# A change to a kernel

A Trainium2 kernel in raw Bass. Each change is traced through the code before it is run; then its result is given, and at the end why.

## The inputs

From the reference program:

~~~python
D_MODEL = 1024
BATCH = 1
SEQ = 512
DEPTH = 2
GRID_W = 64
CTX_LEN = 256
EPS = 1e-6
F_MIN = 1e-6
A_HEAD_DIM = 128
A_HEADS = D_MODEL // (2 * A_HEAD_DIM)
A_WIDTH = A_HEADS * A_HEAD_DIM
HGRN_CHUNK = 64
B_GROUPS = 4
B_WIDTH = D_MODEL - A_WIDTH
B_GROUP_DIM = B_WIDTH // B_GROUPS
B_CHUNK = 128
EV_IN = 5 * A_WIDTH + 2 * B_WIDTH
C_WIDTH = D_MODEL // 4
C_GROUPS = 4
C_GROUP_DIM = C_WIDTH // C_GROUPS
MLA_V_DIM = 128
MLA_HEADS = (D_MODEL - C_WIDTH) // MLA_V_DIM
MLA_NOPE = 128
MLA_ROPE = 64
MLA_QK = MLA_NOPE + MLA_ROPE
Q_LORA = 384
KV_LORA = 256
OD_IN = C_WIDTH + Q_LORA + KV_LORA + MLA_ROPE
ROPE_THETA = 10000.0
ATTN_BLOCK = 128
D_FF = 2816
CONV_W = 3
HEAD_DIM = 64
MIX_WIDTH = D_MODEL
A_HEADS_2 = MIX_WIDTH // 2 // HEAD_DIM
A_PATTERNS = ((128, 1), (512, 4), (2048, 16))
B_HEADS = MIX_WIDTH // 2 // (2 * HEAD_DIM)
C_HEADS = MIX_WIDTH // HEAD_DIM
C_KV_HEADS = C_HEADS // 4
C_HALF_WINDOW = 128
Q_BLOCK = 128
A_WIDTH_2 = A_HEADS_2 * HEAD_DIM
def setup_inputs(seed=0):
    out = dict(first_inputs(seed))
    for name, value in second_inputs(seed + 1).items():
        if name != "x":
            out[name + "_2"] = value
    return out
def setup_inputs(seed=0):
    import zlib
    import numpy as np
    out = dict(_drawn_inputs(seed))
    spreads = {}
    factors = {'ctx': 6.542,
     'norm_mix_w': 7.765,
     'norm_ffn_w': 6.514,
     'ev_onorm_w': 8.0,
     'ev_vnorm_w': 8.0,
     'ev_bs': 3.59,
     'od_qa_norm_w': 8.0,
     'od_w_qb': 2.852,
     'od_kva_norm_w': 8.0,
     'od_q_norm_w': 8.0,
     'od_k_norm_w': 8.0,
     'ffn_conv_b': 8.0,
     'ada_b_2': 4.487,
     'norm_g_2': 5.438,
     'diff_lq1_2': 8.0,
     'diff_lk1_2': 8.0,
     'diff_lq2_2': 8.0,
     'diff_lk2_2': 8.0,
     'diff_subln_g_2': 8.0,
     'c_sink_2': 5.434}
    for name, (base, spread) in spreads.items():
        noise = np.random.default_rng([zlib.crc32(name.encode()), seed]).standard_normal(out[name].shape)
        drawn = base * np.exp(spread * noise) if base else spread * noise
        out[name] = jnp.asarray(drawn.astype(out[name].dtype))
    for name, factor in factors.items():
        out[name] = (out[name] * factor).astype(out[name].dtype)
    return out
~~~

## The kernel

This version passes the check below. Parts that the changes do not touch are left out, as marked.

~~~python
from contextlib import ExitStack
import itertools
import numpy as np
import concourse.bass as bass
from concourse import mybir
F32 = mybir.dt.float32
F32R = mybir.dt.float32r
U32 = mybir.dt.uint32
ALU = mybir.AluOpType
ACT = mybir.ActivationFunctionType
AX = mybir.AxisListType
P = 128
D = 1024
KT = D // P
S = 512
CTX = 256
T = S + CTX
SEGS = [(0, S), (S, CTX)]
FF = 2816
FT = FF // P
EPS = 1e-6
F_MIN = 1e-6
HEADS_M = 6
NSLOT = 3
SLOT = 2 * D
NSQ = 4
# ... lines 27 to 29 left out
LQ, LK, LD = NL, NL + 1, NL + 2
LAM_INIT = 0.8 - 0.6
# ... lines 32 to 38 stand in the diff
def offsets(table):
    at, out = 0, {}
    for name, n in table.items():
        out[name] = (at, at + n)
        at += n
# ... lines 44 to 55 stand in the diff
)
SPLIT_BEFORE, _n = {}, 0
for _name, (_k, _) in SPLIT.items():
# ... lines 59 to 61 left out
B5 = tuple(range(5))
V_RUNS = dict(
    win0=((6, 2, 4, 256, 12, 6),), win1=((6, 2, 4, 256, 12, 6),), wmlp=((2, 2, 4, 256, 4, 6), (4, 2, 4, 256, 7, 6)),
    winE=((8, 4, 2, 512, 8, 4), (20, 4, 2, 512, 20, 4)), winC=((10, 2, 4, 256, 10, 4),),
)
LAST_SUM = dict(
    win0=lambda k: 2 * k + 1 if k < 6 else 14 + 2 * (k - 7), win1=lambda k: 2 * k + 1 if k < 6 else 14 + 2 * (k - 7),
    wmlp=lambda k: (1, 3, 6, 6, 9, 9, 11, 13)[k], wout0=lambda k: 2 * k + 1, winM=lambda k: k if k < 5 else 2 * k - 4, qb=lambda k: k, kvb=lambda k: 7 * (k // 2) + (6 if k % 2 else 3),
# ... lines 70 to 77 stand in the diff
    fa=(4, (0, 1, 2, 3)), ropeq=(3, (0, 1, 2)), fb=(2, (3, 4)),
    mS=(24, (0, 2)), mT=(24, (4,)), mV=(6, (6,)), mL=(6, (7,)), woutM=(8, B8),
    n3=(2, (6, 7)), n3d=(2, (4, 5)), up1=(44, (0, 1, 2, 3)), down1=(8, B8),
# ... lines 81 to 87 left out
    for name, row in table.items():
# ... lines 89 to 94 left out
def bank_use(stage, k, loops=0):
# ... lines 96 to 112 left out
U_HALF = S // 2 + 2
# ... lines 114 to 118 left out
class Step:
    def __init__(self, eng, sem):
        self.eng, self.sem, self.n = eng, sem, 0
    def mark(self, ins):
        self.n += 1
        ins.then_inc(self.sem, 1)
        return self.n
    def link(self, ins):
        self.eng.wait_ge(self.sem, self.mark(ins))
    def settle(self):
        if self.n:
            self.eng.wait_ge(self.sem, self.n)
# ... lines 131 to 137 left out
def two_blocks(nc, dram, out):
    with ExitStack() as ctx:
        def sb(name, *shape):
            return ctx.enter_context(nc.sbuf_tensor(name, [P, *shape], F32))
        def sem(name):
            return ctx.enter_context(nc.semaphore(name))
        ps = ctx.enter_context(nc.psum_tensor("ps", [P, 8, 512], F32))
        const, vecs = sb("const", CONST_N), sb("vecs", VECS_N)
# ... lines 146 to 148 left out
        mod = sb("mod", 2, 48, 2)
        mod2 = sb("mod2", 2, 24)
        gain = sb("gain", 4, KT, 2)
        gain2 = sb("gain2", 2, KT)
        cs = sb("cs", KT, 40)
# ... lines 154 to 156 left out
        SQ = sb("SQ", NSQ, S)
        RS = sb("RS", 2, RS_COLS)
        def rounded(name, *shape):
            return ctx.enter_context(nc.sbuf_tensor(name, [P, *shape], F32R))[:]
# ... lines 161 to 164 left out
        ARENA = 27292
# ... lines 166 to 201 left out
        arena = sb("arena", ARENA)
# ... lines 203 to 207 left out
        def C(name):
            a, b = CONST_AT[name]
            return const[:, a:b]
        def V(name, k=None):
            a, b = VECS_AT[name]
            return vecs[:, a:b] if k is None else vecs[:, a + k:a + k + 1]
# ... lines 214 to 235 left out
        masks = C("masks").rearrange("p (l n) -> p l n", n=P)
# ... lines 237 to 242 left out
        cs_ready = sem("cs_ready")
# ... lines 244 to 251 left out
        u_hi, u_lo, u_row = sem("u_hi"), sem("u_lo"), sem("u_row")
        ada_early = [sem(f"ada_early{u}") for u in range(2 * FIRST_MODS)]
# ... lines 254 to 259 stand in the diff
        v_spent, half_spent = sem("v_spent"), sem("half_spent")
        y_first = sem("y_first")
# ... lines 262 to 266 left out
        def open_bank(eng, stage, k, loops=0):
# ... lines 268 to 273 left out
        def await_sums(eng, stage, k, loops=0):
            b, used = bank_use(stage, k, loops)
            eng.wait_ge(bank_full[b], used + 1)
            return ps[:, b, :]
        def taken(ins, stage, k):
            ins.then_inc(bank_free[bank_use(stage, k)[0]], 1)
        def await_taken(eng, stage, k, loops=0):
            b, used = bank_use(stage, k, loops)
            eng.wait_ge(bank_free[b], used + 1)
        def await_all_taken(eng, stage, n=None):
# ... lines 284 to 286 left out
        def split_use(stage, k, pairs=0):
            n = SPLIT_BEFORE[stage] + k
            return n % 2, pairs + n // 2
        def load_split(eng, stage, k, row, pairs=0):
            p, used = split_use(stage, k, pairs)
            if not (isinstance(used, int) and used == 0):
                eng.wait_ge(raw_spent[p], used)
            L = SPLIT[stage][1]
            eng.dma_start(RAW[p][:, 0:L], dram[stage][row]).then_inc(raw_full[p], 16)
# ... lines 296 to 306 left out
        def v_chunk(stage, k):
            unended = 0
            for x, runs in V_RUNS.items():
                for run in runs:
                    first, n = run[0:2]
# ... lines 312 to 315 left out
        def await_spent(eng, stage, k, pairs=None):
# ... lines 317 to 320 left out
            elif stage[:4] == "down":
# ... lines 322 to 324 left out
                else:
                    p = split_use(stage, k)[0]
                    eng.wait_ge(down_spent[p], down_uses(stage, x, (0 if pairs is None else pairs) + c // 2))
# ... lines 328 to 333 left out
        def split_hi(stage, k, pairs=0, spent=None):
# ... lines 335 to 341 left out
            nc.scalar.activation(WH[p][:, 0:L], RAW[p][:, 0:L], ACT.Copy).then_inc(w_hi, 1)
        def split_lo(stage, k, pairs=0):
            p, _ = split_use(stage, k, pairs)
# ... lines 345 to 350 left out
        def await_parts(eng, stage, k, pairs=0):
# ... lines 352 to 392 left out
        def mean_sum(stage, b):
            return ("nqkM", b) if stage == "nqk" else (stage, batches(stage)[b][0] + b)
        def spread_sum(stage, k):
            return (stage, k) if stage == "nqk" else (stage, k + batch_of(stage, k) + 1)
        def last_square(stage, k, j):
            last = k == batches(stage)[batch_of(stage, k)][-1] and j == len(ITEMS[stage][k][0]) - 1
# ... lines 399 to 432 left out
        def mean(pe, stage, k, some=None):
# ... lines 434 to 502 left out
        def scale_tile(stage, k, j, tick=None):
# ... lines 504 to 527 left out
        def shift_high(stage, k, between=None):
# ... lines 529 to 587 left out
        def unscaled_sums(pe, norm, x, between):
# ... lines 589 to 591 left out
            for k in range(KT):
# ... lines 593 to 595 left out
                for j, (w, u) in enumerate(((wh, uh), (wh, ul), (wl, uh))):
                    begin, end = k == 0 and j == 0, k == KT - 1 and j == 2
                    second = nc.tensor.matmul(banks[0][:, 0:S // 2], w[:, cols], u[:, k, 1, 0:S // 2], start=begin, stop=end)
                    first = nc.tensor.matmul(banks[1][:, 0:U_HALF], w[:, cols], u[:, k, 0, :], start=begin, stop=end)
# ... lines 600 to 648 left out
        def split_features(pe, stage, c, sums, g, kt, width, src, segs, ready=None, loops=0, pairs=0):
# ... lines 650 to 734 left out
        def part_high(x, s, some=range(KT)):
            for k in some:
                nc.scalar.activation(in_part(x, s, k, 0), H[s][:, k, :], ACT.Copy).then_inc(part_hi, 1)
# ... lines 738 to 741 left out
                    nc.gpsimd.tensor_tensor(in_part(x, s, k, 1), H[s][:, k, :], in_part(x, s, k, 0).bitcast(F32),
                                            ALU.subtract).then_inc(part_lo, 1)
# ... lines 744 to 749 stand in the diff
            (2, 3, 2, P), (3, 2, 2), (3, 2, 2, P), at=4 * T)
        A_k, A_b = (A_k0, A_k1), (A_b0, A_b1)
# ... lines 752 to 766 left out
        hg_acc = sem("hg_acc")
# ... lines 768 to 771 left out
        mlp_u = sem("mlp_u")
        mlp_tab = sem("mlp_tab")
# ... lines 774 to 796 stand in the diff
        def wk(w, a):
            return WK[:, w, a, :, :, :].rearrange("p h c n -> p h (c n)")
# ... lines 799 to 847 left out
        NM, LSUM, LINV, SKX = carve((2, 4, 2), (2, 4, 2), (2, 4, 2), (2, 4, 2), at=ARENA - 4 * P)
# ... lines 849 to 889 left out
        def await_values(eng, kind, u):
            p, i = divmod(u, 4)
            if i == 3:
                await_sums(eng, kind + "V", p)
# ... lines 894 to 902 left out
        ITEMS = dict(
            n0=modulated(0, 0, (0, 1), "n0"), ro0=readout_items(0), ro1=readout_items(1), n1=modulated(0, 1, (0, 1), "n1"),
# ... lines 905 to 935 left out
        def _(sp):
            sp.dma_start(vecs[:, :], dram["vecs"]).then_inc(const_in, 16)
            sp.dma_start(const[:, :], dram["const"]).then_inc(const_in, 16)
            sp.dma_start(XL, dram["xl"]).then_inc(x_in, 16)
            sp.dma_start(XC, dram["xc"]).then_inc(x_in, 16)
            for u in range(2 * FIRST_MODS):
                sp.dma_start(ADA_EARLY[:, u, :, :], dram["ada"][u]).then_inc(ada_early[u], 16)
            def load_mods(chunks):
                for v in chunks:
                    if v >= ADA_SLOTS:
                        g, half = divmod(2 * FIRST_MODS + v - ADA_SLOTS, 2)
                        sp.wait_ge(ada_sums if half else ada_half, g + 1)
                    sp.dma_start(ADA[v % ADA_SLOTS], dram["ada"][2 * FIRST_MODS + v]).then_inc(ada_full[v % ADA_SLOTS], 16)
            for k in range(4):
                load_split(sp, "win0", k, k)
            for k in range(2):
                await_taken(sp, *spread_sum("n0", k))
# ... lines 953 to 957 left out
            await_sums(sp, "win0", 18)
# ... lines 959 to 966 left out
            await_sums(sp, "win1", 18)
            load_mods(range(2 * ROUND_MODS, 2 * ROUND_MODS + 2))
            load_mods(range(2 * ROUND_MODS + 4, 4 * ROUND_MODS))
            for k in range(2, 4):
                load_split(sp, "wmlp", k, k)
            sp.wait_ge(ada_sums, len(MODS))
            sp.dma_start(XL, dram["xl"]).then_inc(x_in, 16)
# ... lines 974 to 979 stand in the diff
                    if pp >= 2:
                        k2 = kind if p >= 2 else "a" if kind == "b" else "b"
                        p2 = pp - 2 - PAIRS_BEFORE[k2]
                        await_taken(sp, k2 + "S", 8 * p2 + 7)
                    sp.dma_start(E_BIAS[:, pp % 2, 0:BIAS_PAIR[kind]], dram["bias_" + kind][p])\
# ... lines 985 to 990 stand in the diff
                    with sp.Fori(0, 4) as i:
                        for k in range(2):
                            load_split(sp, stage, k, i * 2 + k, i)
                    await_sums(sp, "winE", 1)
                    tables("a", range(2))
                    first = 8
# ... lines 997 to 1001 left out
                if stage == "winM":
                    await_all_taken(sp, "down0")
                    await_sums(sp, "winM", 1)
                    for name, to in (("cos", M_COS), ("sin", M_SIN)):
                        sp.dma_start(to, dram[name]).then_inc(m_tab, 16)
                    for name, to in (("cc", M_CC), ("dft", M_DFT)):
                        sp.dma_start(to, dram[name]).then_inc(m_dft, 16)
# ... lines 1009 to 1014 left out
                if stage == "winC":
                    for k in range(2):
                        load_split(sp, "woutC", k, k)
                    tables("c", range(2, 8))
            for k in range(0, KT, 2):
                sp.wait_ge(y_out, k + 2)
                sp.dma_start(out[:, k:k + 2, :], HL[:, k:k + 2, :]).then_inc(out_done, 16)
            sp.wait_ge(out_done, 16 * (KT // 2))
# ... lines 1023 to 1031 stand in the diff
                    if v < 0:
                        pe.wait_ge(ada_early[u], 16)
                        w = ADA_EARLY[:, u, :, :]
                    else:
                        pe.wait_ge(ada_full[v % ADA_SLOTS], 16 * (v // ADA_SLOTS + 1))
# ... lines 1037 to 1056 stand in the diff
                if g:
                    mod_turn(g - 1)
                for k in range(2):
                    if g == 3:
                        mean(pe, "n0", k)
# ... lines 1062 to 1080 left out
            def hgrn(r):
                SS, SK, SU = (f"{x}{r}" for x in ("hgS", "hgK", "hgU"))
# ... lines 1083 to 1104 left out
                def updates(n):
                    _, chunks, i = STEPS[n]
                    w, lo = n % 2, min(chunks)
                    await_taken(pe, SK, keys_sum(n))
# ... lines 1109 to 1114 left out
                def outputs(n):
# ... lines 1116 to 1118 left out
                    pe.wait_ge(hg_acc, 6 * r + n + 1)
# ... lines 1120 to 1128 left out
                    sums_done(ins, SU, 2 * n + 1)
                for n in range(7):
# ... lines 1131 to 1153 stand in the diff
                    bank = open_bank(pe, "sv", 2 * q + i)
                    for c in range(n // P):
# ... lines 1156 to 1164 left out
            def ffn(l, segs, norm, after):
                up, down = f"up{l}", f"down{l}"
# ... lines 1167 to 1180 left out
                for x in range(2):
                    def hidden(c, pairs, start, stop):
                        k = RUN * x + c
                        wh, wl = await_parts(pe, down, k, pairs)
                        pe.wait_ge(g_lo, 2 * pairs + (G_BEFORE[l] + k + 1))
# ... lines 1186 to 1327 left out
            def m_scores(u):
# ... lines 1329 to 1335 left out
                _, th, tl = (x[o:o + 64, i * P:(i + 1) * P] for x in m_parts("t", h // 2))
# ... lines 1337 to 1391 left out
            def attention(kind):
# ... lines 1393 to 1416 left out
                def values(u):
# ... lines 1418 to 1423 left out
                    for j, t in enumerate(kts):
                        for x in sets:
                            half = slice(0, P) if kind == "b" else slice(64 * x, 64 * x + 64)
# ... lines 1427 to 1433 left out
                def norms(p):
# ... lines 1435 to 1437 left out
                    for i in range(4):
                        for x in range(1 if kind == "b" else 2):
                            half = slice(0, P) if kind == "b" else slice(64 * x, 64 * x + 64)
# ... lines 1441 to 1454 left out
            def half_sums(c):
                x, first = divmod(c, 3)
# ... lines 1457 to 1499 left out
        def _(act):
            A = nc.scalar.activation
            act.wait_ge(const_in, 32)
# ... lines 1503 to 1515 stand in the diff
                square("n0", k, j)
                if k and j in (2, 4, 6):
                    mod_row(j // 2 - 1)
            mod_row(3)
# ... lines 1520 to 1527 left out
            def y_high(y, to, n):
                for k in range(KT):
                    A(to[:, k, :], y[:, k, 0:n], ACT.Copy).then_inc(y_hi, 1)
            def hgrn(r):
                win, SS, SK, SU = (f"{x}{r}" for x in ("win", "hgS", "hgK", "hgU"))
# ... lines 1533 to 1555 left out
                def turned_keys(n):
                    if n >= 2:
                        await_sums(act, SU, 2 * (n - 2))
                    elif r:
                        await_sums(act, "hgU0", 2 * (n + 4))
                    bank = await_sums(act, SK, keys_sum(n))
                    taken(A(KD[:, n % 2, :, :, :].rearrange("p h c n -> p (h c n)"), bank[:, :], ACT.Copy), SK, keys_sum(n))
                def exps(n, x):
                    d, chunks, _ = STEPS[n]
# ... lines 1565 to 1579 left out
                    elif r:
                        await_sums(act, "hgU0", 2 * (n + 3) + 1)
# ... lines 1582 to 1588 left out
                for n in range(7):
# ... lines 1590 to 1592 left out
                    if n == 6:
                        await_sums(act, SU, 11)
                        if r == 0:
# ... lines 1596 to 1602 stand in the diff
                        for k in range(2):
                            split_hi(following, k)
                        act.wait_ge(h_ready, KT)
                        await_sums(act, SS, (NL + 1) * 4 + NL)
                        part_high(r + 1, 0, range(4))
                    if n == 5:
# ... lines 1609 to 1615 stand in the diff
                load_table(ROOT)
                for k in range(4):
# ... lines 1618 to 1640 left out
            for k in range(KT // 2):
                A(y_part(k, 0), Y[:, k, :], ACT.Copy).then_inc(y_hi, 1)
# ... lines 1643 to 1646 left out
            A(rsq, ssq, ACT.Sqrt, bias=small[:, 0:1], scale=1.0 / P).then_inc(mlp_u, 1)
# ... lines 1648 to 1654 left out
            def ffn(l, segs, after):
                up, down = f"up{l}", f"down{l}"
                ns = len(segs)
                width = sum(SEGS[s][1] for s in segs)
                def gate_pair(c, i, ahead_=True):
                    if ahead_:
                        split_hi(up, 2 * c + 2, 2 * i, (up, 2 * c, i))
                    for x in range(ns):
                        await_taken(act, up, 2 * ns * c + x, i)
                    A(FA[:, c, 0:width], FA[:, c, 0:width], ACT.Silu).then_inc(ffn_silu[c], 1)
                    if c and isinstance(i, int) and i == FT // 2 - 1:
# ... lines 1666 to 1674 stand in the diff
                for c in range(2):
                    gate_pair(c, FT // 2 - 1)
                await_all_taken(act, up)
                for x in range(2):
                    def g_high(c, i=0):
                        A(hidden_parts(l, x, c)[0], inner_pair(c, width, i), ACT.Copy).then_inc(g_hi, 1)
# ... lines 1681 to 1697 left out
            for k in range(KT // 2, KT):
                act.wait_ge(y_ready, k - KT // 2 + 1)
                A(y_part(k, 0), Y[:, k, :], ACT.Copy).then_inc(y_hi, 1)
# ... lines 1701 to 1795 left out
            def part_keys(first, last):
                for what, x in M_PARTED[first:last]:
# ... lines 1798 to 1806 left out
                    whole, high, _ = m_parts(what, x)
                    A(high, whole, ACT.Copy).then_inc(qk_hi, 1)
            part_keys(0, 4)
            for u in range(26):
# ... lines 1811 to 1814 left out
                if u < 24:
# ... lines 1816 to 1822 left out
                    A(M_P[:, u % 3, :], ps[:, b:b + 2, :].rearrange("p b n -> p (b n)")[:, 0:T], ACT.Exp,
                      bias=NM[:, h % 2, i, 0:1], scale=float(192 ** -0.5),
# ... lines 1825 to 1919 left out
        def _(pool):
            TT = nc.gpsimd.tensor_tensor
            def differences(r, n, between=None):
                d, chunks, _ = STEPS[n]
# ... lines 1924 to 1930 left out
                for l, m in enumerate(LEVELS):
# ... lines 1932 to 1935 left out
                    early, late = half(b, m, False), half(b, m, True)
# ... lines 1937 to 1979 left out
            for stage, (n, _) in SPLIT.items():
                if stage in ("win0", "win1", "wmlp"):
                    continue
                first = 0
                if stage in parted:
                    first = 1
# ... lines 1986 to 1989 left out
                    if parted[stage] in DEFERRED:
                        first = 2
# ... lines 1992 to 1997 left out
                    if stage == "winM":
                        first = 3
# ... lines 2000 to 2003 left out
                if stage == "kvb":
# ... lines 2005 to 2007 left out
                    for c in range(2, 6):
                        for k in QK_MEANS[c - 2]:
                            if k >= 9:
                                await_taken(pool, "kvb", key_sum(*divmod(k - 9, 2)))
                            pool_square("nqk", k, 0)
                        split_lo(stage, c)
                    for k in range(11, 21):
                        await_taken(pool, "kvb", key_sum(*divmod(k - 9, 2)))
# ... lines 2016 to 2032 left out
                if stage == "woutE":
                    first = 1
# ... lines 2035 to 2048 left out
        def _(dve):
            step = Step(dve, dve_step)
            TT, TS, STT = nc.vector.tensor_tensor, nc.vector.tensor_scalar, nc.vector.scalar_tensor_tensor
            nc.vector.memset(cs[:, :, :], 0.0).then_inc(cs_ready, 1)
# ... lines 2053 to 2055 left out
            TT(small[:, 72:80], V("lb"), V("lb"), ALU.subtract).then_inc(lb_step, 1)
            lam = V("lam").rearrange("p (a n) -> p a n", a=4)
            for x in range(2):
                nc.vector.tensor_tensor_reduce(SQ[:, x, 0:64], lam[:, 2 * x, :], lam[:, 2 * x + 1, :], 1.0, 0.0,
                                               ALU.mult, ALU.add, small[:, 1 + x:2 + x]).then_inc(lb_step, 1)
            step.mark(TS(small[:, 6:7], V("subln", 0), 1.0 - LAM_INIT, None, ALU.mult))
            dve.wait_ge(lam_sem, 1)
            step.link(nc.vector.reciprocal(small[:, 80:88], small[:, 72:80]))
            step.link(TT(small[:, 72:80], small[:, 72:80], small[:, 80:88], ALU.mult))
            step.link(TT(small[:, 56:64], small[:, 72:80], small[:, 72:80], ALU.subtract))
            step.mark(TS(small[:, 64:72], small[:, 56:64], -1.0, 1.0, ALU.mult, ALU.add))
# ... lines 2067 to 2082 stand in the diff
                              V(("nm", "nf")[which] + str(l)).unsqueeze(2).to_broadcast([P, KT, 2]), ALU.add, ALU.mult))
            for k, j in squared("n0"):
                if j:
                    add_square("n0", k, j)
                if k and j in (4, 6):
                    mod_column(j // 2 - 2)
            for k in range(2):
                invert("n0", k)
            for g in range(2, FIRST_MODS):
                mod_column(g)
            await_all_taken(dve, "adaT")
# ... lines 2094 to 2098 left out
            def hgrn(r):
                win, SS, SK, SU = (f"{x}{r}" for x in ("win", "hgS", "hgK", "hgU"))
                for d in range(2):
# ... lines 2102 to 2112 left out
                    TS(k[:, :, :], b[:, :, :], -1.0, 1.0, ALU.mult, ALU.add).then_inc(hg_f, 1)
# ... lines 2114 to 2127 left out
                def operands(n):
                    d, chunks, _ = STEPS[n]
# ... lines 2130 to 2143 left out
                def mask_scores(n):
# ... lines 2145 to 2156 left out
                    dve.sem_inc(hg_acc, 1)
# ... lines 2158 to 2175 left out
                def results(n):
                    _, chunks, _ = STEPS[n]
# ... lines 2178 to 2193 left out
                for n in range(6):
                    if n < 5:
                        operands(n + 1)
                    mask_scores(n)
                    if n:
# ... lines 2199 to 2209 stand in the diff
                TT(Y[:, 2 * r:2 * r + 2, :], Y[:, 2 * r:2 * r + 2, :], A_g[:, :, :], ALU.mult).then_inc(hg_round, 1)
# ... lines 2211 to 2220 stand in the diff
                TT(y_part(k, 1), Y[:, k, :], y_part(k, 0).bitcast(F32), ALU.subtract).then_inc(y_lo, 1)
            for k in range(KT // 2):
# ... lines 2223 to 2226 left out
            nc.vector.tensor_reduce(ssq, VSQ, AX.X, ALU.add).then_inc(mlp_u, 1)
# ... lines 2228 to 2263 left out
            def ffn(l, segs, after):
                up, down = f"up{l}", f"down{l}"
                ns = len(segs)
                inner, width = G.rearrange("p k n -> p (k n)"), sum(SEGS[s][1] for s in segs)
                cw = V(f"cw{l}")
                taps = l * (FT // 2) * 4
                rounds = l * (FT // 2)
                gate2 = lambda k, s: mod[:, l, 40 + k, s:s + 1]
                def first_low():
# ... lines 2273 to 2279 stand in the diff
                            if unscaled:
                                times_row(step, "n3", 0, GATE[:, 0, :])
                                step.link(TS(GATE[:, 0, :], GATE[:, 0, :], shift_col(0), None, ALU.add))
                                bank = GATE[:, 0, :]
                            else:
                                bank = await_sums(dve, up, g + x, i)
                            TS(FA[:, c, a:a + n], bank[:, 0:n], cw[:, bass.ds(i * 2 + (FT + c), 1)],
                               V(f"cb{l}")[:, bass.ds(i * 2 + c, 1)], ALU.mult, ALU.add).then_inc(ffn_tap[c], 1)
                            dve.wait_ge(ffn_tap[c], i * (2 * ns) + (taps + 2 * x + 1))
                            STT(FA[:, c, a + 1:a + n], bank[:, 0:n - 1], cw[:, bass.ds(i * 2 + c, 1)],
                                FA[:, c, a + 1:a + n], ALU.mult, ALU.add).then_inc(ffn_tap[c], 1)
                            dve.wait_ge(ffn_tap[c], i * (2 * ns) + (taps + 2 * x + 2))
                            taken(STT(FA[:, c, a:a + n - 1], bank[:, 1:n], cw[:, bass.ds(i * 2 + (2 * FT + c), 1)],
                                      FA[:, c, a:a + n - 1], ALU.mult, ALU.add), up, g + x)
                        if unscaled:
                            times_row(step, "n3", 1, GATE[:, 1, :])
# ... lines 2296 to 2301 stand in the diff
                        for x, s in enumerate(segs):
                            a, n = SEGS[s]
# ... lines 2304 to 2315 stand in the diff
                    def g_low(c, i=0, x=x):
                        hi, lo = hidden_parts(l, x, c)
# ... lines 2318 to 2370 left out
            def rotate(stage, g, x, before):
# ... lines 2372 to 2378 left out
                TT(x, x, M_TMP, ALU.add).then_inc(m_rope, 1)
# ... lines 2380 to 2401 left out
            def m_bound(u):
# ... lines 2403 to 2405 left out
                nm = NM[:, h % 2, i, 0:1]
# ... lines 2407 to 2439 left out
            def attention(kind, gates):
# ... lines 2441 to 2466 left out
                def turned(u):
# ... lines 2468 to 2519 left out
            for h in range(4):
                scale("nB", h)
                await_taken(dve, *spread_sum("nB", h))
                TT(HL[:, 4 + h, :], HL[:, 4 + h, :], E_G[:, 4 + h, :], ALU.mult).then_inc(y_ready, 1)
# ... lines 2524 to 2542 left out
def shape_tables():
    f = np.float32
    i = np.arange(P)
    const = np.zeros((P, CONST_N), f)
# ... lines 2547 to 2568 left out
    row, col = np.arange(S) // 64, np.arange(S) % 64
# ... lines 2570 to 2578 left out
    cc = np.concatenate([np.kron(eye2, np.cos(a64)), -np.kron(eye2, np.sin(a64))], 1) / np.sqrt(S * 64.0)
# ... lines 2580 to 2590 left out
    pairs = lambda x: x.reshape(-1, 2, P, x.shape[-1]).transpose(0, 2, 1, 3).reshape(-1, P, 2 * x.shape[-1])
    bias_a, bias_c = pairs(bias_a), pairs(bias_c)
    return {k: np.ascontiguousarray(v, dtype=f) for k, v in dict(
        const=const, cos=np.cos(ang), sin=np.sin(ang), cc=cc, dft=dft, bias_a=bias_a, bias_b=bias_b,
# ... lines 2595 to 2599 left out
def laid_out(a):
    r = np.arange
    narrow = [r(c * P, (c + 1) * P) for c in range(64)]
    def col(v):
        v = np.asarray(v)
        return v.reshape(-1, P).T
    out = dict(shape_tables())
    for l in range(2):
        w = a["ffn_w_up"][l]
# ... lines 2609 to 2617 stand in the diff
    for h in range(2):
        tiles = chunks_of(w, [x + 256 * h + r(P) for at in (1024, 1536, 0, 2048) for x in (at, at + P)])
        out[f"win{h}"] = np.concatenate([tiles[:6], value_chunks(w, 512 + 256 * h, 2, 4, 256), tiles[6:]])
    tiles = chunks_of(w, [2560 + P * k + r(P) for k in range(4)])
    out["wmlp"] = np.concatenate([tiles[:2], value_chunks(w, 3072, 2, 4, 256), value_chunks(w, 3328, 2, 4, 256), tiles[2:]])
# ... lines 2623 to 2630 left out
        for first, n, per, width, _, _ in runs:
# ... lines 2632 to 2636 left out
    out["woutE"] = np.concatenate([np.concatenate(list(two), 1)[None] for two in in_halves] + [chunks_of(w, narrow[6:8])])
    heads = np.concatenate([h * 64 + r(64) for h in BANDED_ORDER])
    out["winC"] = chunks_of(a["c_w_in_2"][0], [heads[P * c:P * c + P] for c in range(8)]
# ... lines 2640 to 2646 stand in the diff
        vecs[f"ab{l}"], vecs[f"ab{2 + l}"] = col(a["ada_b"][l]), col(a["ada_b_2"][l])
        vecs[f"nm{l}"], vecs[f"nf{l}"] = col(a["norm_mix_w"][l]), col(a["norm_ffn_w"][l])
        vecs[f"ng{l}"] = col(a["norm_g_2"][l])
        vecs[f"cw{l}"], vecs[f"cb{l}"] = col(a["ffn_conv_w"][l]), col(a["ffn_conv_b"][l])
# ... lines 2651 to 2663 left out
def kernel(**inputs):
# ... lines 2665 to 2668 left out
    dram = {k: nc.dram_tensor(k + "_dram", v.shape, F32, kind="ExternalInput").ap() for k, v in arrays.items()}
# ... lines 2670 to 2674 left out
~~~

## The check

Each version is built for the chip and then run in the instruction-level simulator with its race detector on. The run must end, and the outputs must be finite and agree with the reference within bounds. A version can fail by a data race, a semaphore race, a deadlock, NaN or inf, wrong values, a read of memory that it has not written, or a refusal by the build. The simulator fills memory that was never written with NaN and refuses most reads of bytes that still belong to an earlier tile.

## Change 1, to the kernel above

~~~diff
--- before.py
+++ after.py
@@ -32,7 +32,7 @@
 WINDOW = 128
 CONST = dict(ident=P, ones=P, ones64=P, rot=P, masks=2 * (len(LEVELS) + 1) * P, scan=T + 1, pick=12)
 VECS = dict(
-    c=KT, cc=KT, c2=KT, ab0=48, ab1=48, ab2=24, ab3=24, nm0=KT, nm1=KT, nf0=KT, nf1=KT, ng0=KT, ng1=KT,
+    c=KT, cc=KT, ab0=48, ab1=48, ab2=24, ab3=24, nm0=KT, nm1=KT, nf0=KT, nf1=KT, ng0=KT, ng1=KT,
     fg=KT, lb=8, onorm=1, cw0=3 * FT, cw1=3 * FT, cb0=FT, cb1=FT, qa=3, kva=2, qn=1, qp=1, kn=1, kp=1,
     subln=1, lam=4 * 64, sink=16,
 )
@@ -44,12 +44,14 @@
     return out, at
 CONST_AT, CONST_N = offsets(CONST)
 VECS_AT, VECS_N = offsets(VECS)
-MODS = [(b, l, 3 * c) for b, n in ((0, 16), (1, 8)) for l in range(2) for c in range(n)]
+MODS = [3 * c for c in range(16)]
 ADA_COLS = 3 * P
 FIRST_MODS = 6
 ADA_SLOTS = 4
 ADA_BANK = 7
 ROUND_MODS = (len(MODS) - FIRST_MODS) // 2
+LATER = dict(up0=(0, 16), up1=(16, 12))
+LATER_PER = 4
 SPLIT = dict(
     win0=(10, D), win1=(10, D), wmlp=(8, D), wout0=(8, D), up0=(2 * FT, D), down0=(FT, D), winM=(8, D), qb=(9, 3 * P), kvb=(6, 4 * P), woutM=(8, D),
     up1=(2 * FT, D), down1=(FT, D), winE=(32, D), woutE=(8, D), winC=(20, D), woutC=(8, D),
@@ -70,8 +72,8 @@
     woutM=lambda k: k, winE=lambda k: k, woutE=lambda k: 2 * (k - 3) + 1 if k < 6 else k, winC=lambda k: k, woutC=lambda k: k,
 )
 SUMS = dict(
-    adaT=(FIRST_MODS, (4, 5)), n0=(4, (0, 1, 2, 3)), win0=(19, B5), hgS0=(30, B5), hgK0=(13, (5,)), hgU0=(12, (6,)), ro0=(5, (5, 6)),
-    win1=(19, B5), hgS1=(30, B5), hgK1=(13, (5,)), hgU1=(12, (6,)), ro1=(5, (5, 6)),
+    adaT=(FIRST_MODS, (4, 5)), n0=(4, (0, 1, 2, 3)), win0=(19, B5), hgS0=(30, B5), hgK0=(11, (5,)), hgU0=(12, (6,)), ro0=(5, (5, 6)),
+    win1=(19, B5), hgS1=(30, B5), hgK1=(11, (5,)), hgU1=(12, (6,)), ro1=(5, (5, 6)),
     wmlp=(14, B5), sv=(8, B8), wout0=(16, B8),
     n1=(4, B8), up0=(88, B8), down0=(12, B8),
     n2=(4, (5, 6)), n2d=(2, (7, 4)), winM=(11, B5), nlat=(7, (5, 6, 7)), qb=(9, B8), ropek=(1, (7,)), kvb=(21, B5), nqkM=(2, (5,)), nqk=(21, (6, 7)),
@@ -254,6 +256,9 @@
         ada_full = [sem(f"ada_full{c}") for c in range(ADA_SLOTS)]
         ada_half, ada_sums = sem("ada_half"), sem("ada_sums")
         ada_row = sem("ada_row")
+        late_full = [sem(f"late_full{x}") for x in range(2)]
+        late_used, late_mod = sem("late_used"), sem("late_mod")
+        late_c, late_silu = sem("late_c"), sem("late_silu")
         x_in = sem("x_in")
         raw_full, raw_spent, down_spent = ([sem(f"{x}{p}") for p in range(2)] for x in ("raw_full", "raw_spent", "down_spent"))
         w_hi = sem("w_hi")
@@ -744,6 +749,12 @@
         ADA_EARLY, = carve((2 * FIRST_MODS, 4, ADA_COLS))
         ADA_ROW, = carve((3, ADA_COLS), at=ARENA - 3 * ADA_COLS)
         ADA = [tiles(XB, 4 * ADA_COLS * c, 4, ADA_COLS) for c in range(ADA_SLOTS)]
+        at = CONST_AT["masks"][0]
+        LATE_W = [const[:, at + x * D:at + (x + 1) * D] for x in range(2)]
+        assert at + 2 * D <= CONST_N
+        LATE_C = arena[:, ARENA - 1156:ARENA - 1156 + D]
+        LATE_CC = SQ.rearrange("p k n -> p (k n)")[:, 0:D]
+        LATE_SUM = cs[:, 0, 0:LATER_PER]
         Y, = carve((8, T))
         (A_q, A_k0, A_b0, A_k1, A_b1, A_v, A_g, WK, ACC, KD, ST, EL, QB) = carve(
             (2, T), (2, T), (2, T), (2, T), (2, T), (6, 256), (2, T), (2, NL + 3, 2, 2, P), (2, 2, 2, P), (2, 2, 2, P),
@@ -774,23 +785,14 @@
         y_ready = sem("y_ready")
         STEPS = hgrn_steps()
         def step_mods(r, n):
-            return FIRST_MODS + ROUND_MODS * r + 3 * n
-        def batch_of_mods(g):
-            return divmod(g - FIRST_MODS, 3)
-        def rows_before(g):
-            return g if g < FIRST_MODS else FIRST_MODS + batch_of_mods(g)[0]
-        def row_place(g):
-            n = batch_of_mods(g)[0] % (ROUND_MODS // 3)
-            return g % 3 if g < FIRST_MODS else 2 if n == 6 else n % 2
+            return FIRST_MODS + ROUND_MODS * r + n
         def keys_sum(n):
             return 2 * n - 1 if n else 0
         def turn_sums(g):
             if g < FIRST_MODS:
                 return "adaT", g
-            r, n = divmod(batch_of_mods(g)[0], ROUND_MODS // 3)
-            return f"hgK{r}", 2 * (n + 1) if n < 5 else 6 + n
-        def last_turned(g):
-            return g < FIRST_MODS or batch_of_mods(g)[1] == 2
+            r, n = divmod(g - FIRST_MODS, ROUND_MODS)
+            return f"hgK{r}", 2 * (n + 1)
         def half(ap, m, second):
             v = ap.rearrange("p h (g x) -> p h g x", x=2 * m)
             return v[:, :, :, m:2 * m] if second else v[:, :, :, 0:m]
@@ -974,6 +976,39 @@
             sp.dma_start(XC, dram["xc"]).then_inc(x_in, 16)
             for k in range(4, 8):
                 load_split(sp, "wmlp", k, k)
+            def late_vector(to, x):
+                sp.dma_start(to, dram["late_c"][x]).then_inc(late_c, 16)
+            def late_pair(stage, q):
+                first, _ = LATER[stage]
+                m = LATER_PER * first + 2 * q
+                for x in range(2):
+                    if not (isinstance(q, int) and m == 0):
+                        sp.wait_ge(late_used, m + (x - 1))
+                    sp.dma_start(LATE_W[x], dram["late_w"][m + x]).then_inc(late_full[x], 16)
+            def load_up(stage):
+                n, pairs = SPLIT[stage][0], 2 * LATER[stage][1]
+                for k in range(4):
+                    load_split(sp, stage, k, k)
+                if stage == "up0":
+                    for s in range(2):
+                        await_sums(sp, *mean_sum("n1", s))
+                    sp.wait_ge(hg_acc, 12)
+                    late_vector(LATE_C, 0)
+                    late_vector(LATE_CC, 1)
+                else:
+                    await_sums(sp, "mL", HEADS_M - 1)
+                    late_vector(LATE_C, 2)
+                late_pair(stage, 0)
+                with sp.Fori(2, pairs // 2 + 1) as i:
+                    for k in range(2):
+                        load_split(sp, stage, k, i * 2 + k, i)
+                        late_pair(stage, i * 2 + (k - 3))
+                load_split(sp, stage, 0, pairs + 2, pairs // 2 + 1)
+                late_pair(stage, pairs - 1)
+                load_split(sp, stage, 1, pairs + 3, pairs // 2 + 1)
+                with sp.Fori(pairs // 2 + 2, n // 2) as i:
+                    for k in range(2):
+                        load_split(sp, stage, k, i * 2 + k, i)
             def tables(kind, pairs):
                 for p in pairs:
                     pp = PAIRS_BEFORE[kind] + p
@@ -985,6 +1020,9 @@
                         .then_inc(e_bias[pp % 2], 16)
             for stage, (n, _) in SPLIT.items():
                 if stage in ("win0", "win1", "wmlp"):
+                    continue
+                if stage in LATER:
+                    load_up(stage)
                     continue
                 first = 2 if stage in ("woutE", "woutC") else 0
                 if stage == "winE":
@@ -1023,9 +1061,8 @@
         @block.tensor
         def _(pe):
             def mod_sums(g):
-                x = 0 if g < FIRST_MODS else batch_of_mods(g)[1]
-                if g and x == 0:
-                    pe.wait_ge(ada_row, rows_before(g))
+                if g:
+                    pe.wait_ge(ada_row, g)
                 for half in range(2):
                     u = 2 * g + half
                     v = u - 2 * FIRST_MODS
@@ -1037,20 +1074,18 @@
                         w = ADA[v % ADA_SLOTS]
                     for j in range(4):
                         ins = nc.tensor.matmul(ps[32 * j:32 * j + 32, ADA_BANK, 0:ADA_COLS],
-                                               cs[:, 4 * half + j, 8 - 4 * x:40 - 4 * x], w[:, j, :],
-                                               start=(half == 0 and x == 0), stop=(half == 1 and last_turned(g)),
+                                               cs[:, 4 * half + j, 8:40], w[:, j, :], start=(half == 0), stop=(half == 1),
                                                skip_group_check=True)
                     ins.then_inc(ada_sums if half else ada_half, 1)
             def mod_turn(g):
-                n, row = 4 if g < FIRST_MODS else 12, rows_before(g)
                 bank = open_bank(pe, *turn_sums(g))
-                pe.wait_ge(ada_row, row + 1)
+                pe.wait_ge(ada_row, g + 1)
                 for i in range(3):
-                    ins = nc.tensor.matmul(bank[:, n * i:n * i + n], ADA_ROW[:, row_place(g), i * P:(i + 1) * P],
-                                           C("pick")[:, 0:n], start=True, stop=True)
+                    ins = nc.tensor.matmul(bank[:, 4 * i:4 * i + 4], ADA_ROW[:, g % 3, i * P:(i + 1) * P],
+                                           C("pick")[:, 0:4], start=True, stop=True)
                 sums_done(ins, *turn_sums(g))
             pe.wait_ge(const_in, 32)
-            pe.wait_ge(cs_ready, 4)
+            pe.wait_ge(cs_ready, 3)
             pe.wait_ge(ident_ready, 1)
             for g in range(FIRST_MODS):
                 mod_sums(g)
@@ -1131,23 +1166,21 @@
                     g = step_mods(r, n)
                     if n < 6:
                         scores(n)
-                    mod_sums(g)
+                    if n < ROUND_MODS:
+                        mod_sums(g)
                     if n:
                         outputs(n - 1)
-                    mod_sums(g + 1)
                     if n < 6:
                         updates(n)
-                    if n:
+                    if 1 <= n <= ROUND_MODS:
                         mod_turn(g - 1)
-                    mod_sums(g + 2)
                 first_chunks(r + 1, "wmlp" if r else "win1")
-                mod_turn(step_mods(r, 6) + 2)
                 means(pe, f"ro{r}")
             hgrn(0)
             hgrn(1)
             for c in range(2, 8):
                 mlp_chunk(c)
-            pe.wait_ge(ada_row, rows_before(len(MODS)))
+            pe.wait_ge(ada_row, len(MODS))
             pe.wait_ge(mlp_v, 1)
             for q in range(4):
                 for i, (a, n) in enumerate(SEGS):
@@ -1503,13 +1536,12 @@
             act.wait_ge(cs_ready, 1)
             A(cs[:, :, 8], V("c"), ACT.Silu).then_inc(cs_ready, 1)
             A(cs[:, :, 9], V("cc"), ACT.Silu).then_inc(cs_ready, 1)
-            A(cs[:, :, 10], V("c2"), ACT.Silu).then_inc(cs_ready, 1)
             act.wait_ge(lb_step, 3)
             A(small[:, 72:80], small[:, 72:80], ACT.Exp)
             A(small[:, 3:5], small[:, 1:3], ACT.Exp).then_inc(lam_sem, 1)
             def mod_row(g):
                 act.wait_ge(ada_sums, g + 1)
-                A(ADA_ROW[:, row_place(g), :], ps[:, ADA_BANK, 0:ADA_COLS], ACT.Copy).then_inc(ada_row, 1)
+                A(ADA_ROW[:, g % 3, :], ps[:, ADA_BANK, 0:ADA_COLS], ACT.Copy).then_inc(ada_row, 1)
             act.wait_ge(x_in, 32)
             load_table(ROOT)
             for k, j in squared("n0"):
@@ -1596,7 +1628,8 @@
                             part_high(1, 0, range(5, KT))
                     if n < 4:
                         exps(n + 2, 0)
-                    mod_row(g + 2)
+                    if n < ROUND_MODS:
+                        mod_row(g)
                     if n < 4:
                         exps(n + 2, 1)
                     if n == 4:
@@ -1609,7 +1642,7 @@
                         await_sums(act, SS, (NL + 1) * 5 + NL)
                         await_sums(act, SU, 10)
                         part_high(r + 1, 0, range(4, KT) if r else range(4, 5))
-                await_sums(act, SK, 11)
+                await_sums(act, *turn_sums(step_mods(r, ROUND_MODS - 1)))
                 part_high(r + 1, 1)
                 A(A_g[:, :, :], A_g[:, :, :], ACT.Silu).then_inc(hg_g, 1)
                 await_taken(act, SU, 11)
@@ -1666,9 +1699,16 @@
                         A(hidden_parts(l, 0, 0)[0], inner_pair(0, width), ACT.Copy).then_inc(g_hi, 1)
                     if ahead_:
                         split_hi(up, 2 * c + 3, 2 * i, (up, 2 * c + 1, i))
+                def late_silus(vectors, loaded):
+                    act.wait_ge(late_c, 16 * loaded)
+                    for x in vectors:
+                        A(x, x, ACT.Silu).then_inc(late_silu, 1)
                 if l:
                     gate_pair(0, 0, False)
                     gate_pair(1, 0)
+                    late_silus((LATE_C,), 3)
+                else:
+                    late_silus((LATE_C, LATE_CC), 2)
                 with act.Fori(l, FT // 2 - 1) as i:
                     for c in range(2):
                         gate_pair(c, i)
@@ -2067,16 +2107,32 @@
             step.link(TT(small[:, 5:6], small[:, 4:5], small[:, 3:4], ALU.subtract))
             step.link(TS(small[:, 5:6], small[:, 5:6], -LAM_INIT, None, ALU.add))
             def mod_column(g):
-                b, l, k = MODS[g]
-                n, x = (4, 0) if g < FIRST_MODS else (12, 4 * batch_of_mods(g)[1])
-                turned = await_sums(dve, *turn_sums(g))[:, 0:3 * n].rearrange("p (i v) -> p i v", v=n)[:, :, x:x + 4]
-                bias = V(f"ab{2 * b + l}")[:, k:k + 3]
-                if b == 0:
-                    ins = TT(mod[:, l, k:k + 3, :], turned[:, :, 0:2], bias.unsqueeze(2).to_broadcast([P, 3, 2]), ALU.add)
-                else:
-                    ins = TT(mod2[:, l, k:k + 3], turned[:, :, 2], bias, ALU.add)
-                if last_turned(g):
-                    taken(ins, *turn_sums(g))
+                k = MODS[g]
+                turned = await_sums(dve, *turn_sums(g))[:, 0:12].rearrange("p (i v) -> p i v", v=4)
+                taken(TT(mod[:, 0, k:k + 3, :], turned[:, :, 0:2], V("ab0")[:, k:k + 3].unsqueeze(2).to_broadcast([P, 3, 2]),
+                         ALU.add), *turn_sums(g))
+            def late_sums(l, i, c, half):
+                group = i * 2 + (c + (LATER["up1"][0] - 2 if l else 0))
+                x = 2 * half
+                for t in range(2):
+                    dve.wait_ge(late_full[t], group * 32 + (16 * half + 16))
+                    vector = LATE_CC if l == 0 and x + t == 3 else LATE_C
+                    nc.vector.tensor_tensor_reduce(LATE_W[t], LATE_W[t], vector, 1.0, 0.0, ALU.mult, ALU.add,
+                                                   LATE_SUM[:, x + t:x + t + 1]).then_inc(late_used, 1)
+                if half:
+                    dve.wait_ge(late_used, group * 4 + 4)
+                    if l:
+                        k = i * 8 + (4 * c - 8)
+                        ab = VECS_AT["ab2"][0]
+                        TT(mod2.rearrange("p l k -> p (l k)")[:, bass.ds(k, 4)], LATE_SUM, vecs[:, bass.ds(k + ab, 4)],
+                           ALU.add).then_inc(late_mod, 1)
+                    else:
+                        m, ab = mod.rearrange("p l k v -> p (l k v)"), VECS_AT["ab1"][0]
+                        for j in range(3):
+                            TT(m[:, bass.ds(i * 12 + (6 * c + 2 * j + 96), 1)], LATE_SUM[:, j:j + 1],
+                               vecs[:, bass.ds(i * 6 + (3 * c + j + ab), 1)], ALU.add)
+                        TT(m[:, bass.ds(i * 4 + (2 * c + 97), 1)], LATE_SUM[:, 3:4], vecs[:, bass.ds(i * 2 + (c + ab), 1)],
+                           ALU.add).then_inc(late_mod, 1)
             def gains(l, which):
                 o = 24 * which + 8
                 step.mark(STT(gain[:, 2 * l + which, :, :], mod[:, l, o:o + 8, :], 1.0,
@@ -2199,11 +2255,8 @@
                         results(n - 1)
                     states(n)
                     if n:
-                        for x in range(3):
-                            mod_column(step_mods(r, n - 1) + x)
+                        mod_column(step_mods(r, n - 1))
                 results(5)
-                for x in range(6):
-                    mod_column(step_mods(r, 5) + x)
                 scales(f"ro{r}")
                 await_all_taken(dve, f"ro{r}")
                 dve.wait_ge(hg_g, r + 1)
@@ -2211,10 +2264,7 @@
             hgrn(0)
             hgrn(1)
             await_taken(dve, *turn_sums(len(MODS) - 1))
-            for l, which in ((0, 1), (1, 0), (1, 1)):
-                gains(l, which)
-            for l in range(2):
-                step.mark(STT(gain2[:, l, :], mod2[:, l, 8:16], 1.0, V(f"ng{l}"), ALU.add, ALU.mult))
+            gains(0, 1)
             step.settle()
             def both_low(k):
                 dve.wait_ge(y_hi, k + 1)
@@ -2273,7 +2323,7 @@
                     hi, lo = hidden_parts(l, 0, 0)
                     dve.wait_ge(g_hi, G_BEFORE[l] + 1)
                     TT(lo, inner_pair(0, width), hi.bitcast(F32), ALU.subtract).then_inc(g_lo, 1)
-                def gate_pair(c, i, unscaled=False):
+                def gate_pair(c, i, unscaled=False, later=False):
                         g = 2 * ns * c
                         for x, s in enumerate(segs):
                             a, n = SEGS[s]
@@ -2296,6 +2346,8 @@
                             dve.wait_ge(ffn_silu[c], i + (rounds + 1))
                             taken(STT(inner[:, 0:S], GATE[:, 1, :], shift_col(1), FA[:, c, 0:S], ALU.add, ALU.mult), up, 1)
                             return
+                        if later:
+                            late_sums(l, i, c, 0)
                         dve.wait_ge(ffn_silu[c], i + (rounds + 1))
                         if c and isinstance(i, int) and i == FT // 2 - 1:
                             first_low()
@@ -2304,12 +2356,27 @@
                             bank = await_sums(dve, up, g + ns + x, i)
                             taken(TT(inner[:, bass.ds(i * (2 * width) + (c * width + a), n)],
                                      bank[:, 0:n], FA[:, c, a:a + n], ALU.mult), up, g + ns + x)
+                        if later:
+                            late_sums(l, i, c, 1)
                 if l:
                     gate_pair(0, 0, True)
                     gate_pair(1, 0)
-                with dve.Fori(l, FT // 2 - 1) as i:
+                dve.wait_ge(late_silu, l + 2)
+                n = LATER[up][1] // 2
+                with dve.Fori(l, l + n) as i:
+                    for c in range(2):
+                        gate_pair(c, i, later=True)
+                with dve.Fori(l + n, FT // 2 - 1) as i:
                     for c in range(2):
                         gate_pair(c, i)
+                dve.wait_ge(late_mod, sum(LATER[up]))
+                if l:
+                    for x in range(2):
+                        step.mark(STT(gain2[:, x, :], mod2[:, x, 8:16], 1.0, V(f"ng{x}"), ALU.add, ALU.mult))
+                else:
+                    for which in range(2):
+                        gains(1, which)
+                step.settle()
                 for c in range(2):
                     gate_pair(c, FT // 2 - 1)
                 for x in range(2):
@@ -2609,9 +2676,12 @@
         out[f"up{l}"] = chunks_of(w, [x + r(j * P, (j + 1) * P) for j in range(FT) for x in (0, FF)])
         down = a["ffn_w_down"][l].reshape(FT, P, D)
         out[f"down{l}"] = down.reshape(FT // 2, 2, P, 2, S).transpose(3, 0, 2, 1, 4).reshape(FT, P, D)
-    ada = [a["ada_w"], a["ada_w_2"]]
-    out["ada"] = np.stack([ada[b][l].reshape(2, 4, P, -1)[half, :, :, P * k:P * k + ADA_COLS].transpose(1, 0, 2)
-                           for b, l, k in MODS for half in range(2)])
+    out["ada"] = np.stack([a["ada_w"][0].reshape(2, 4, P, -1)[half, :, :, P * k:P * k + ADA_COLS].transpose(1, 0, 2)
+                           for k in MODS for half in range(2)])
+    first, second = a["ada_w"][1].T.reshape(48, P, D), np.concatenate([w.T.reshape(24, P, D) for w in a["ada_w_2"]])
+    late = [first[k] for g in range(LATER["up0"][1]) for k in (3 * g, 3 * g + 1, 3 * g + 2, g)] + list(second)
+    out["late_w"] = np.stack(late)
+    out["late_c"] = np.stack([np.broadcast_to(np.asarray(v).reshape(1, D), (P, D)) for v in (a["c"], a["c_ctx"], a["c_2"])])
     w = a["ev_w_in"][0]
     def value_chunks(w, at, n, per, width):
         return w[:, at:at + width].reshape(n, per, P, width).transpose(0, 2, 1, 3).reshape(n, P, -1)
@@ -2640,7 +2710,7 @@
                             + [1024 + P * c + r(P) for c in range(4)] + [1536 + heads[P * c:P * c + P] for c in range(8)])
     out["winC"] = in_runs(out["winC"], a["c_w_in_2"][0], V_RUNS["winC"])
     out["woutC"] = chunks_of(a["c_w_out_2"][0][heads], narrow[:8])
-    vecs = dict(c=col(a["c"]), cc=col(a["c_ctx"]), c2=col(a["c_2"]), lb=col(a["ev_lb_logits"]),
+    vecs = dict(c=col(a["c"]), cc=col(a["c_ctx"]), lb=col(a["ev_lb_logits"]),
                 onorm=col(a["ev_onorm_w"]), qa=col(a["od_qa_norm_w"]), kva=col(a["od_kva_norm_w"]),
                 subln=col(a["diff_subln_g_2"]), fg=col(a["final_g_2"]))
     for l in range(2):
~~~

### Trace

1. The hunks in order.
- VECS loses `c2`. MODS becomes 16 entries. LATER is `up0=(0, 16), up1=(16, 12)`.
- SUMS: hgK0 and hgK1 shrink from 13 to 11.
- New semaphores: late_full, late_used, late_mod, late_c, late_silu.
- New overlays: LATE_W over const masks, LATE_C in the arena, LATE_CC in SQ, LATE_SUM in cs.
- step_mods, turn_sums and rows are renumbered.
- SP gains late_pair and load_up.
- PE: mod_sums and mod_turn are simplified, and cs_ready becomes 3. One PE mod_sums and one turn remain per step.
- ACT: one row per step, a changed await before `part_high(r + 1, 1)`, and late_silus.
- DVE: mod_column, late_sums, `gain`/`gain2` moved into ffn, and a split Fori.
- Host: ada, late_w, late_c, vecs.

2. Does the ada count close? ROUND_MODS = (16-6)//2 = 5. ADA halves are 32, minus 12 early, giving v = 0..19; the visible calls end at `4 * ROUND_MODS` = 20. Turns take hgK indices 2(n+1) = 2..10 and keys take 0,1,3,5,7,9, so 11 in all, with no gap. The cs_ready producers are the memset and two Silus, 3. Counts close.

3. ADA_BANK: mod_sums(g) waits `pe.wait_ge(ada_row, g)`, so row g-1 has been copied before a start=True overwrite. ADA_ROW slot g%3 is rewritten by row g+3, whose sums PE issues after mod_turn(g). The last PE guard, `ada_row` at 16, equals the row count. Ordered.

4. ACT's await moves from hgK 11 to hgK 10. Index 10 is issued at n=5, before outputs(5). Can part_high overwrite operands of outputs(5)? At n == 6 ACT has already run `await_sums(act, SU, 11)`, and outputs posts `2 * n + 1` = 11 for n=5. Closed by that line.

5. Overlays. LATE_W overwrites masks; SP first runs `sp.wait_ge(hg_acc, 12)`, which is six increments in each of two rounds. LATE_CC overwrites SQ slots 0 and 1 after both n1 mean sums. LATE_C covers the old ADA_ROW, whose PE reads precede n1's sums on PE. Some other users of the arena tail are in omitted lines. `pick` lies at the end of const; whether the overlay reaches it depends on LEVELS, which is left out, but its last turn is finished by then.

6. late_full and late_used. Pair m, buffer x, waits late_used m+x-1, exactly the use of chunk m-2+x. Group 0 half 0 waits 16, half 1 waits 32; group 1 waits 48 and 64; group 15 half 1 waits 512. One DMA per buffer is in flight, which suits the Trainium skill's DMA page: only the full 16 means landed. TT reads of LATE_SUM follow `late_used` group*4+4, so the reduce outputs have completed.

7. Indices. For l=0, group g = 2i+c writes flat 96+6g+2j (layer 1, v=0) and 97+2g (v=1, rows 0..15). For l=1, i=1,c=0 gives group 16 and k=0; i=6,c=1 gives group 27 and k=44, the end of 48. late_mod reaches 16, then 28. All match the 112 host rows.

8. Does gains(1, 1) read only written bytes? It reads `mod[:, l, o:o + 8, :]` with o=32 and both v columns. Column v=1 is now written only for rows 0..15 of layer 1, so rows 32..39 have no visible writer. The old mod_column wrote both columns of all 48. Unless an omitted memset covers it, `gain[:, 3, :, 1]` takes NaN. up1 has 44 sums for 44 weight chunks, one segment, so the visible sizes show no output using that column.

9. up0 load order. SP loads chunks 0..3, the two vectors and pair 0. At i=2 it loads chunk 4, then pair 1, which waits late_used 1 and 2. DVE uses pair 0 at tile 0, half 0, with late_silu already 2 because ACT runs late_silus before its Fori. Middle trip i=10: chunks 20 and 21 with pairs 17 and 18. End: Fori(2,17) reaches chunk 33 and pair 30, then chunk 34, pair 31, chunk 35, then 36..43. Progress holds.

10. up1 load order. SP loads chunks 0..3, LATE_C and pair 0 (waits 63 and 64, already met). At i=2, k=0 it loads chunk 4, then `late_pair(stage, i * 2 + (k - 3))` is q=1: m=64+2=66, and x=0 waits late_used ≥ 65. Chunk 5 comes only at k=1, after that wait.

11. Who raises late_used to 65? The first up1 reduce, in group 16, inside `dve.Fori(l, l + n)`. Before that loop stands `dve.wait_ge(late_silu, l + 2)`, which is 3. The count is 2 after up0.

12. Who makes late_silu 3? ACT's `late_silus((LATE_C,), 3)`, queued after `gate_pair(0, 0, False)` and `gate_pair(1, 0)`. The latter has ahead_ true: with c=1, i=0 it runs `split_hi(up, 2 * c + 2, ...)` on chunk 4, the Silu, then `split_hi(up, 2 * c + 3, ...)` on chunk 5. That split reads RAW, filled by SP's chunk 5 load. Its wait line is omitted, but the read needs that load.

13. Could anything break it? SP needs DVE's reduce, DVE needs ACT's vector Silu, ACT is held at chunk 5's split, and chunk 5 is behind SP's wait. ScalarE's queue is strict FIFO by the Trainium skill's PSUM page, so the later Silu cannot pass. No other line increments late_used or late_silu. The cycle closes on every schedule. up0 escapes it because its late_silus come before any gate_pair.

14. Ranking: the unwritten v=1 column comes earlier in time, but it feeds no visible output and could be covered by an omitted initialisation; it may show as NaN on the way. The SP, DVE, ACT cycle at the start of up1 is fixed by the printed lines and stops the run regardless of timing. The forecast is a hang in up1, with the NaN read as the main rival.

Verdict before the run: it deadlocks (chance of passing: 4 in 100).

### Result

The version read memory that it had not written, or went out of bounds.

~~~text
RuntimeError: Attempt to read data for sbuf tensor mod (id: 10) accessed memory that's partially uninitialized
~~~

## Trying a fix

Step 8 found this fault: the uninitialized `mod` of the message is the `gains(1, 1)` read of rows 32..39, column 1, which `late_sums` never writes. That column has no printed use, so `gains` should skip it. Steps 10 to 13 name a second fault, the up1 load cycle. Its pairs must start two tiles later.

~~~diff
--- before.py
+++ after.py
@@ -988,4 +988,5 @@
             def load_up(stage):
                 n, pairs = SPLIT[stage][0], 2 * LATER[stage][1]
+                late = 2 if stage == "up1" else 0
                 for k in range(4):
                     load_split(sp, stage, k, k)
@@ -1000,12 +1001,14 @@
                     late_vector(LATE_C, 2)
                 late_pair(stage, 0)
-                with sp.Fori(2, pairs // 2 + 1) as i:
+                for k in range(4, 4 + 2 * late):
+                    load_split(sp, stage, k, k)
+                with sp.Fori(2 + late, pairs // 2 + 1 + late) as i:
                     for k in range(2):
                         load_split(sp, stage, k, i * 2 + k, i)
-                        late_pair(stage, i * 2 + (k - 3))
-                load_split(sp, stage, 0, pairs + 2, pairs // 2 + 1)
+                        late_pair(stage, i * 2 + (k - 3 - 2 * late))
+                load_split(sp, stage, 0, pairs + 2 + 2 * late, pairs // 2 + 1 + late)
                 late_pair(stage, pairs - 1)
-                load_split(sp, stage, 1, pairs + 3, pairs // 2 + 1)
-                with sp.Fori(pairs // 2 + 2, n // 2) as i:
+                load_split(sp, stage, 1, pairs + 3 + 2 * late, pairs // 2 + 1 + late)
+                with sp.Fori(pairs // 2 + 2 + late, n // 2) as i:
                     for k in range(2):
                         load_split(sp, stage, k, i * 2 + k, i)
@@ -2136,6 +2139,7 @@
             def gains(l, which):
                 o = 24 * which + 8
-                step.mark(STT(gain[:, 2 * l + which, :, :], mod[:, l, o:o + 8, :], 1.0,
-                              V(("nm", "nf")[which] + str(l)).unsqueeze(2).to_broadcast([P, KT, 2]), ALU.add, ALU.mult))
+                n = 1 if l and which else 2
+                step.mark(STT(gain[:, 2 * l + which, :, 0:n], mod[:, l, o:o + 8, 0:n], 1.0,
+                              V(("nm", "nf")[which] + str(l)).unsqueeze(2).to_broadcast([P, KT, n]), ALU.add, ALU.mult))
             for k, j in squared("n0"):
                 if j:
~~~

The narrowed gain reads only column 0 of rows 32..39, all written. In up1 chunks 0..7 now load before pair 1, so ScalarE passes chunk 5 and later chunk 6. The loop runs i=4..14 with pairs 1..22, then chunk 30, pair 23, chunk 31 and chunks 32..43: 44 chunks and 24 pairs, none missing. The risks are a left-out reader of the skipped gain column, and the arena tail under `LATE_C` in up1, which no run has reached. Chance of passing: 77 in 100.

The patched version passed the check.

The run confirms both patches together; neither was tested alone, and nothing was run on a chip. The narrowed read removes the refused access, and the longer lead cures the up1 cycle; it gives up the early loads of pairs from 1 on. "Its pairs must start two tiles later" overstates it: pair 0 stays behind chunk 3, and by the printed order one tile would already load chunks 5 and 6 before pair 1.

## Why change 1 failed

The deciding rule is the check's own: memory never written may not be read by an elementwise instruction such as this one, whether or not the result is used. Before the change `mod_column` wrote both vector columns of all 48 rows of each layer, which protected the whole-column read in `gains`.

On a chip the read would return leftover bytes. The operation is elementwise, so they reach only column 1 of `gain[:, 3]`. up1 has 44 sums for 44 chunks, one segment, and the patched version leaves that column unwritten and passes. Only the checker objects to this read, so this half of the patch changes no value that the outputs use; the half that a chip needs is the changed load order.

The second fault has another rule: a queue that waits in program order may not wait for work that needs a load standing later in that same queue. In up1 the late groups start at tile 2, so the pair schedule taken from up0 ran two tiles early. up0 starts them at tile 0, and the old kernel had no pair waits between the chunk loads. On a chip this cycle would stop the run too.

The trace in hindsight. Step 14 went wrong. Step 8 had found the unwritten rows 32..39, yet step 14 set them aside because they feed "no visible output". Whether a value is used later does not matter under a check that fails on the read itself. Nor would it surface as NaN on the way, as steps 8 and 14 have it: the message is a refusal of the read. The order was also printed: the read follows `dve.wait_ge(late_mod, sum(LATER[up]))` with l = 0, in up0's `ffn`, so it precedes any stop in up1.

The cycle of steps 10 to 13 follows from the printed lines together with `split_hi`'s wait for its load, which is left out. The failing run ended before it, so no run has shown the cycle itself. The patched version leaves `late_silus((LATE_C,), 3)` where it was and loads chunks 4..7 before pair 1.

Moving that vector Silu forward would not have been enough. Pair 2 waits for `late_used` 67, the second half of group 16. That half follows the gate Silu of tile 2, and `gate_pair(0, 1)` runs chunk 6's split before it. Chunk 6's load stands behind pair 2.

To carry over. When a change narrows which elements of a buffer are written, compare every remaining read slice with the new written set. Under a check that refuses unwritten reads, rank such a read by when it executes, even if its result is never used. When a load schedule is reused for a loop whose consumer starts later, put before each wait every load that the consumer needs to reach the awaited use. Shifting the waits by as many tiles as the consumer starts later does this here, but a smaller shift may do.
